# Scheduler slack for PE work in the gate, dt and SSD sections, a wider layer-1 embed staging buffer, and output stores moved to the ACT queue

A Trainium2 kernel in Tile, reviewed for correctness before it was run.

## The reference

~~~python
import jax
import jax.numpy as jnp
from jax import lax
import numpy as np
D_MODEL = 1024
BATCH = 1
SEQ = 512
DEPTH = 2
DEC_BATCH = 8
DEC_SEQ = 1
PAST_LEN = 4096
PAGE_SIZE = 128
D_PLE = 256
EPS = 1e-6
CONV_W = 4
D_A = D_MODEL
A_BLOCKS = 8
A_BLK = D_A // A_BLOCKS
LRU_C = 8.0
D_B = D_MODEL
HD_B = 64
H_B = D_B // HD_B
N_B = 128
G_B = 2
CONV_DIM_B = D_B + 2 * G_B * N_B
CHUNK_B = 128
D_C = 2 * D_MODEL
H_C = 16
DK_C = 128
DV_C = D_C // H_C
HK_C = H_C * DK_C
CHUNK_C = 64
SUB_C = 16
N_AB = (DEPTH + 1) // 2
N_C = DEPTH // 2
IN_AB = 2 * D_A + D_B + CONV_DIM_B + H_B
IN_C = 2 * HK_C + 2 * D_C
kernel_name = 'hybrid_rglru_ssd_hgrn2_decode_step'
F32 = jnp.float32
def rmsnorm(x, w):
    xf = x.astype(F32)
    y = xf * lax.rsqrt(jnp.mean(xf * xf, axis=-1, keepdims=True) + EPS)
    return (y * w.astype(F32)).astype(x.dtype)
def causal_conv(x, buf, w, b):
    L = x.shape[1]
    xp = jnp.concatenate([buf.astype(x.dtype), x], axis=1).astype(F32)
    w = w.astype(F32)
    y = b.astype(F32) + xp[:, 0:L] * w[0]
    for kk in range(1, CONV_W):
        y = y + xp[:, kk:kk + L] * w[kk]
    return y, xp[:, L:].astype(x.dtype)
def rg_lru(x, h0, w_r, b_r, w_i, b_i, lam):
    Bsz, L, _ = x.shape
    xb = x.reshape(Bsz, L, A_BLOCKS, A_BLK)
    r = jax.nn.sigmoid(jnp.einsum('blkc,kcd->blkd', xb, w_r.astype(F32)).reshape(Bsz, L, D_A) + b_r.astype(F32))
    gi = jax.nn.sigmoid(jnp.einsum('blkc,kcd->blkd', xb, w_i.astype(F32)).reshape(Bsz, L, D_A) + b_i.astype(F32))
    log_a = -LRU_C * r * jax.nn.softplus(-lam.astype(F32))
    a = jnp.exp(log_a)
    u = jnp.sqrt(-jnp.expm1(2.0 * log_a)) * (gi * x)
    def combine(lhs, rhs):
        a1, b1 = lhs
        a2, b2 = rhs
        return a1 * a2, a2 * b1 + b2
    a_cum, h_part = lax.associative_scan(combine, (a, u), axis=1)
    h = h_part + a_cum * h0.astype(F32)[:, None]
    return h, h[:, -1]
def ssd_scan(x, dt, a_neg, bm, cm, s0):
    Bsz, L = x.shape[:2]
    qc = CHUNK_B if L >= CHUNK_B else L
    lp = -(-L // qc) * qc
    nc = lp // qc
    hg = H_B // G_B
    def padt(t):
        return jnp.pad(t, [(0, 0), (0, lp - L)] + [(0, 0)] * (t.ndim - 2))
    xc = padt(x).reshape(Bsz, nc, qc, G_B, hg, HD_B)
    dtc = padt(dt).reshape(Bsz, nc, qc, G_B, hg)
    bc = padt(bm).reshape(Bsz, nc, qc, G_B, N_B)
    cc = padt(cm).reshape(Bsz, nc, qc, G_B, N_B)
    acs = jnp.cumsum(dtc * a_neg.reshape(G_B, hg), axis=2)
    tri = jnp.tril(jnp.ones((qc, qc), bool))
    seg = jnp.where(tri[:, :, None, None], acs[:, :, :, None] - acs[:, :, None], -jnp.inf)
    cb = jnp.einsum('bctgn,bcsgn->bctsg', cc, bc)
    wts = cb[..., None] * jnp.exp(seg) * dtc[:, :, None]
    y_diag = jnp.einsum('bctsgh,bcsghp->bctghp', wts, xc)
    a_last = acs[:, :, -1]
    st = jnp.einsum('bcsgn,bcsgh,bcsghp->bcghpn', bc, jnp.exp(a_last[:, :, None] - acs) * dtc, xc)
    def step(s, inp):
        st_c, al = inp
        return jnp.exp(al)[..., None, None] * s + st_c, s
    s_fin, s_start = lax.scan(step, s0.reshape(Bsz, G_B, hg, HD_B, N_B),
                              (st.transpose(1, 0, 2, 3, 4, 5), a_last.transpose(1, 0, 2, 3)))
    y_off = jnp.einsum('bctgn,cbghpn,bctgh->bctghp', cc, s_start, jnp.exp(acs))
    y = (y_diag + y_off).reshape(Bsz, lp, H_B, HD_B)[:, :L]
    return y, s_fin.reshape(Bsz, H_B, HD_B, N_B)
def hgrn2_scan(q, k, v, g, s0):
    Bsz, L = q.shape[:2]
    ss = SUB_C if L >= SUB_C else L
    qc = CHUNK_C if L >= CHUNK_C else -(-L // ss) * ss
    lp = -(-L // qc) * qc
    nc = lp // qc
    ns = qc // ss
    def chunks(t):
        t = jnp.pad(t, ((0, 0), (0, lp - L), (0, 0), (0, 0)))
        return t.reshape(Bsz, nc, ns, ss, H_C, t.shape[-1]).transpose(1, 0, 4, 2, 3, 5)
    tri = jnp.tril(jnp.ones((ss, ss), bool))
    off = jnp.tril(jnp.ones((ns, ns), bool), -1)
    eye = jnp.eye(ns, dtype=F32)
    def step(S, inp):
        qs, ks, vs, gs = inp
        bcum = jnp.cumsum(gs.reshape(Bsz, H_C, qc, DK_C), axis=2).reshape(Bsz, H_C, ns, ss, DK_C)
        b0 = bcum[:, :, :, :1] - gs[:, :, :, :1]
        o_inter = jnp.einsum('bhitk,bhkv->bhitv', qs * jnp.exp(bcum), S)
        q_t = qs * jnp.exp(bcum - b0)
        e_off = jnp.where(off[:, :, None, None], b0[:, :, :, None] - bcum[:, :, None], -jnp.inf)
        a_off = jnp.einsum('bhitk,bhijsk->bhijts', q_t, ks[:, :, None] * jnp.exp(e_off))
        e_diag = jnp.where(tri[:, :, None], bcum[:, :, :, :, None] - bcum[:, :, :, None], -jnp.inf)
        a_diag = jnp.einsum('bhitk,bhisk,bhitsk->bhits', qs, ks, jnp.exp(e_diag))
        a_all = a_off + eye[:, :, None, None] * a_diag[:, :, :, None]
        o_intra = jnp.einsum('bhijts,bhjsv->bhitv', a_all, vs)
        b_last = bcum[:, :, -1, -1]
        k_dec = ks * jnp.exp(b_last[:, :, None, None] - bcum)
        S_new = jnp.exp(b_last)[..., None] * S + jnp.einsum('bhisk,bhisv->bhkv', k_dec, vs)
        return S_new, o_inter + o_intra
    S_fin, o = lax.scan(step, s0.astype(F32), (chunks(q), chunks(k), chunks(v), chunks(g)))
    o = o.transpose(1, 0, 3, 4, 2, 5).reshape(Bsz, lp, H_C, DV_C)[:, :L]
    return o, S_fin
def per_layer_embed(h, p, w_proj, w_gate):
    gate = jax.nn.sigmoid((h @ w_gate).astype(F32))
    return h + (gate * (p @ w_proj).astype(F32)).astype(h.dtype)
def layer_ab(h, p, s_ah, s_ac, s_bs, s_bc, norm_w, w_in, a_conv_w, a_conv_b, a_w_r, a_b_r, a_w_i, a_b_i,
             a_lam, b_conv_w, b_conv_b, b_dt_bias, b_a_log, b_d, b_norm_w, w_out, ple_w, ple_g):
    Bsz, L, _ = h.shape
    u = rmsnorm(h, norm_w) @ w_in
    a_x, a_gate, b_z, b_xbc, b_dt = jnp.split(
        u, [D_A, 2 * D_A, 2 * D_A + D_B, 2 * D_A + D_B + CONV_DIM_B], axis=-1)
    a_xc, new_ac = causal_conv(a_x, s_ac, a_conv_w, a_conv_b)
    a_y, new_ah = rg_lru(a_xc, s_ah, a_w_r, a_b_r, a_w_i, a_b_i, a_lam)
    a_out = a_y * jax.nn.silu(a_gate.astype(F32))
    xbc, new_bc = causal_conv(b_xbc, s_bc, b_conv_w, b_conv_b)
    xbc = jax.nn.silu(xbc)
    bx, bb, bcm = jnp.split(xbc, [D_B, D_B + G_B * N_B], axis=-1)
    dt = jax.nn.softplus(b_dt.astype(F32) + b_dt_bias.astype(F32))
    a_neg = -jnp.exp(b_a_log.astype(F32))
    bx4 = bx.reshape(Bsz, L, H_B, HD_B)
    y, new_bs = ssd_scan(bx4, dt, a_neg, bb.reshape(Bsz, L, G_B, N_B), bcm.reshape(Bsz, L, G_B, N_B),
                         s_bs.astype(F32))
    y = (y + b_d.astype(F32)[:, None] * bx4).reshape(Bsz, L, D_B) * jax.nn.silu(b_z.astype(F32))
    yg = y.reshape(Bsz, L, G_B, D_B // G_B)
    yg = yg * lax.rsqrt(jnp.mean(yg * yg, axis=-1, keepdims=True) + EPS)
    b_out = yg.reshape(Bsz, L, D_B) * b_norm_w.astype(F32)
    mix = jnp.concatenate([a_out, b_out], axis=-1).astype(h.dtype) @ w_out
    h = h + mix
    h = per_layer_embed(h, p, ple_w, ple_g)
    return h, new_ah, new_ac, new_bs, new_bc
def layer_c(h, p, s_c, lb, norm_w, w_in, c_norm_w, w_out, ple_w, ple_g):
    Bsz, L, _ = h.shape
    u = rmsnorm(h, norm_w) @ w_in
    q, fx, v, gate = jnp.split(u, [HK_C, 2 * HK_C, 2 * HK_C + D_C], axis=-1)
    fx = fx.astype(F32)
    g = jnp.logaddexp(jnp.log(lb), jnp.log1p(-lb) + jax.nn.log_sigmoid(fx))
    k = (1.0 - lb) * jax.nn.sigmoid(-fx)
    shp = (Bsz, L, H_C, DK_C)
    o, new_c = hgrn2_scan(q.astype(F32).reshape(shp) * (DK_C ** -0.5), k.reshape(shp),
                          v.astype(F32).reshape(Bsz, L, H_C, DV_C), g.reshape(shp), s_c)
    o = o * lax.rsqrt(jnp.mean(o * o, axis=-1, keepdims=True) + EPS)
    o = o.reshape(Bsz, L, D_C) * c_norm_w.astype(F32) * jax.nn.silu(gate.astype(F32))
    h = h + o.astype(h.dtype) @ w_out
    h = per_layer_embed(h, p, ple_w, ple_g)
    return h, new_c
def setup_inputs(seed: int = 0) -> dict:
    key = jax.random.key(seed)
    ks = jax.random.split(key, 40)
    def nrm(k, shape, s):
        return s * jax.random.normal(k, shape, F32)
    a0 = jax.random.uniform(ks[15], (N_AB, D_A), F32, 0.9, 0.999)
    sa = a0 ** (1.0 / LRU_C)
    a_lam = jnp.log(sa) - jnp.log1p(-sa)
    dt0 = jnp.exp(jax.random.uniform(ks[18], (N_AB, H_B), F32, np.log(1e-3), np.log(0.1)))
    b_dt_bias = dt0 + jnp.log(-jnp.expm1(-dt0))
    b_a_log = jnp.log(jax.random.uniform(ks[19], (N_AB, H_B), F32, 1.0, 16.0))
    return {
        'x_prompt': nrm(ks[0], (BATCH, SEQ, D_MODEL), 1.0),
        'x_sample': nrm(ks[1], (DEC_BATCH, DEC_SEQ, D_MODEL), 1.0),
        'p_prompt': nrm(ks[2], (DEPTH, BATCH, SEQ, D_PLE), 1.0),
        'p_sample': nrm(ks[3], (DEPTH, DEC_BATCH, DEC_SEQ, D_PLE), 1.0),
        'state_a_h': nrm(ks[4], (N_AB, DEC_BATCH, D_A), 0.5),
        'state_a_conv': nrm(ks[5], (N_AB, DEC_BATCH, CONV_W - 1, D_A), 1.0),
        'state_b_ssm': nrm(ks[6], (N_AB, DEC_BATCH, H_B, HD_B, N_B), 0.3),
        'state_b_conv': nrm(ks[7], (N_AB, DEC_BATCH, CONV_W - 1, CONV_DIM_B), 1.0),
        'state_c': nrm(ks[8], (N_C, DEC_BATCH, H_C, DK_C, DV_C), 0.3),
        'norm_w': 1.0 + nrm(ks[9], (DEPTH, D_MODEL), 0.02),
        'norm_f': 1.0 + nrm(ks[10], (D_MODEL,), 0.02),
        'ab_w_in': nrm(ks[11], (N_AB, D_MODEL, IN_AB), D_MODEL ** -0.5),
        'a_conv_w': nrm(ks[12], (N_AB, CONV_W, D_A), 0.5),
        'a_conv_b': nrm(ks[13], (N_AB, D_A), 0.01),
        'a_w_r': nrm(ks[14], (N_AB, A_BLOCKS, A_BLK, A_BLK), A_BLK ** -0.5),
        'a_b_r': nrm(ks[16], (N_AB, D_A), 0.01),
        'a_w_i': nrm(ks[17], (N_AB, A_BLOCKS, A_BLK, A_BLK), A_BLK ** -0.5),
        'a_b_i': nrm(ks[20], (N_AB, D_A), 0.01),
        'a_lam': a_lam,
        'b_conv_w': nrm(ks[21], (N_AB, CONV_W, CONV_DIM_B), 0.5),
        'b_conv_b': nrm(ks[22], (N_AB, CONV_DIM_B), 0.01),
        'b_dt_bias': b_dt_bias,
        'b_a_log': b_a_log,
        'b_d': 1.0 + nrm(ks[23], (N_AB, H_B), 0.02),
        'b_norm_w': 1.0 + nrm(ks[24], (N_AB, D_B), 0.02),
        'ab_w_out': nrm(ks[25], (N_AB, D_A + D_B, D_MODEL), (D_A + D_B) ** -0.5),
        'c_w_in': nrm(ks[26], (N_C, D_MODEL, IN_C), D_MODEL ** -0.5),
        'c_lb': nrm(ks[27], (DEPTH, HK_C), 0.1),
        'c_norm_w': 1.0 + nrm(ks[28], (N_C, D_C), 0.02),
        'c_w_out': nrm(ks[29], (N_C, D_C, D_MODEL), D_C ** -0.5),
        'ple_proj': nrm(ks[30], (DEPTH, D_PLE, D_MODEL), D_PLE ** -0.5),
        'ple_gate': nrm(ks[31], (DEPTH, D_MODEL, D_MODEL), D_MODEL ** -0.5),
    }
def reference(x_prompt, x_sample, p_prompt, p_sample, state_a_h, state_a_conv, state_b_ssm, state_b_conv,
              state_c, norm_w, norm_f, ab_w_in, a_conv_w, a_conv_b, a_w_r, a_b_r, a_w_i, a_b_i, a_lam,
              b_conv_w, b_conv_b, b_dt_bias, b_a_log, b_d, b_norm_w, ab_w_out, c_w_in, c_lb, c_norm_w,
              c_w_out, ple_proj, ple_gate):
    lb_tab = jnp.cumsum(jax.nn.softmax(c_lb.astype(F32), axis=0), axis=0)
    lb_tab = lb_tab - lb_tab[:1]
    bp = x_prompt.shape[0]
    hp, hs = x_prompt, x_sample
    ah_p, ac_p, bs_p, bc_p, c_p = [], [], [], [], []
    ah_s, ac_s, bs_s, bc_s, c_s = [], [], [], [], []
    for i in range(DEPTH):
        j = i // 2
        if i % 2 == 0:
            w = (norm_w[i], ab_w_in[j], a_conv_w[j], a_conv_b[j], a_w_r[j], a_b_r[j], a_w_i[j], a_b_i[j],
                 a_lam[j], b_conv_w[j], b_conv_b[j], b_dt_bias[j], b_a_log[j], b_d[j], b_norm_w[j],
                 ab_w_out[j], ple_proj[i], ple_gate[i])
            hp, s1, s2, s3, s4 = layer_ab(
                hp, p_prompt[i], jnp.zeros((bp, D_A), F32), jnp.zeros((bp, CONV_W - 1, D_A), x_prompt.dtype),
                jnp.zeros((bp, H_B, HD_B, N_B), F32), jnp.zeros((bp, CONV_W - 1, CONV_DIM_B), x_prompt.dtype), *w)
            ah_p.append(s1); ac_p.append(s2); bs_p.append(s3); bc_p.append(s4)
            hs, s1, s2, s3, s4 = layer_ab(hs, p_sample[i], state_a_h[j], state_a_conv[j], state_b_ssm[j],
                                          state_b_conv[j], *w)
            ah_s.append(s1); ac_s.append(s2); bs_s.append(s3); bc_s.append(s4)
        else:
            lb = lb_tab[i]
            w = (norm_w[i], c_w_in[j], c_norm_w[j], c_w_out[j], ple_proj[i], ple_gate[i])
            hp, s1 = layer_c(hp, p_prompt[i], jnp.zeros((bp, H_C, DK_C, DV_C), F32), lb, *w)
            c_p.append(s1)
            hs, s1 = layer_c(hs, p_sample[i], state_c[j], lb, *w)
            c_s.append(s1)
    y_prompt = rmsnorm(hp, norm_f)
    y_sample = rmsnorm(hs, norm_f)
    return (y_prompt, y_sample,
            jnp.stack(ah_p), jnp.stack(ac_p), jnp.stack(bs_p), jnp.stack(bc_p), jnp.stack(c_p),
            jnp.stack(ah_s), jnp.stack(ac_s), jnp.stack(bs_s), jnp.stack(bc_s), jnp.stack(c_s))
_drawn_inputs = setup_inputs
def setup_inputs(seed=0):
    import zlib
    import numpy as np
    out = dict(_drawn_inputs(seed))
    spreads = {}
    factors = {'norm_f': 8.314,
     'a_b_r': 24.327,
     'a_b_i': 8.0,
     'b_conv_b': 3.873,
     'b_d': 30.01,
     'b_norm_w': 4.371,
     'c_norm_w': 24.372}
    for name, (base, spread) in spreads.items():
        noise = np.random.default_rng([zlib.crc32(name.encode()), seed]).standard_normal(out[name].shape)
        drawn = base * np.exp(spread * noise) if base else spread * noise
        out[name] = jnp.asarray(drawn.astype(out[name].dtype))
    for name, factor in factors.items():
        out[name] = (out[name] * factor).astype(out[name].dtype)
    return out
~~~

## The kernel before

This version passed the check below.

Parts that the change does not touch are left out, as marked.

~~~python
import heapq
import math
from collections import defaultdict
from contextlib import ExitStack, contextmanager
import concourse.bass as bass
import concourse.tile as tile
from concourse import mybir
from concourse.masks import make_identity
from concourse._compat import with_exitstack
F32 = mybir.dt.float32
F32R = mybir.dt.float32r
U32 = mybir.dt.uint32
I32 = mybir.dt.int32
AF = mybir.ActivationFunctionType
ALU = mybir.AluOpType
AX = mybir.AxisListType
SBUF = bass.MemoryType.SB
PSUM = bass.MemoryType.PSUM
DRAM = bass.MemoryType.DRAM
MUL, ADD, SUB, MAX, MIN = ALU.mult, ALU.add, ALU.subtract, ALU.max, ALU.min
T = 512
NS = 8
N = T + NS
HN = N // 2
D = 1024
KT = D // 128
NH = 16
CH = 128
NCH = T // CH
EPS = 1e-6
LN2 = math.log(2.0)
LB_FAST = math.exp(-1.1)
LEV = [64, 32, 16, 8, 4, 2, 1]
SETS = {"E": "exp_and_others", "L": "natural_log", "S": "sigmoid_and_others", "Q": "sqrt_and_others"}
IN_SET = {AF.Exp: "E", AF.Tanh: "ES", AF.Ln: "L", AF.Sqrt: "Q", AF.Sigmoid: "S"}
SYNC = 0.12
PATIENCE = 3.26
ROW = 1 << 24
SPLIT_AHEAD, LOAD_AHEAD = 1.67, 11.54
MARGIN = 38.78
HOLD_DVE, HOLD_ACT, HOLD_POOL, URGENT = 0.6, 0, 0.6, 30.0
# ... lines 42 to 62 left out
COST = {
# ... lines 64 to 80 left out
class View:
# ... lines 82 to 87 left out
    def __getitem__(self, idx):
        idx = idx if isinstance(idx, tuple) else (idx,)
        off, dims = self.off, []
        for i, (s, n) in enumerate(self.dims):
            x = idx[i] if i < len(idx) else slice(None)
            if isinstance(x, slice):
                lo, hi, st = x.indices(n)
                off += lo * s
                dims.append((s * st, max(0, (hi - lo + st - 1) // st)))
            else:
                off += (x % n) * s
        return self._new(off, dims, ("__getitem__", (idx,), {}))
    def rearrange(self, pattern, **sizes):
        def parse(side):
            out, group = [], None
            for tok in side.replace("(", " ( ").replace(")", " ) ").split():
                if tok == "(":
                    group = []
                elif tok == ")":
                    out.append(group)
                    group = None
                elif group is not None:
                    group.append(tok)
                else:
# ... lines 112 to 142 left out
            return 0, 1, self.off, self.off + 1 + sum(s * (n - 1) for s, n in self.dims)
        r, lo = divmod(self.off, ROW)
        return (r, r + self.dims[0][1], lo, lo + 1 + sum(s * (n - 1) for s, n in self.dims[1:]))
    def resolve(self):
        ap = self.buf.real
        for name, a, k in self.chain:
            ap = getattr(ap, name)(*a, **k)
        return ap
def _meet(a, b):
    return a[2] < b[3] and b[2] < a[3] and a[0] < b[1] and b[0] < a[1]
class Op:
    def __init__(self, plan, prio, i):
        self.plan, self.prio, self.i = plan, prio, i
        self.forms, self.preds, self.soft, self.succ, self.bufs = {}, {}, {}, [], {}
        self.size, self.cols, self.wait, self.ready, self.taken, self.main = 0, 0.0, 0, 0.0, None, False
        self.pinned = plan.pinned
class Plan:
    def __init__(self, engines, pools, banks):
        self.engines, self.pools, self.banks = engines, pools, banks
        self.ops, self.slots, self.pos, self.open, self.gate = [], defaultdict(list), 0.0, None, None
        self.shift, self.rate, self.pinned = 0.0, 0.0, False
    def tile(self, pool, shape, dt, tag, name, bufs=1, space=SBUF):
        s = self.slots[pool, tag]
        born = None
        if tag != "ax" and len(s) >= bufs:
            born = self.barrier(s[-bufs].used)
            s[-bufs].dead = name
        b = Buf(pool, list(shape), dt, tag, name, bufs, space, born)
        if tag != "ax":
            s.append(b)
        dims, st = [], 1
        for n in reversed(shape[1:]):
            dims.append((st, n))
            st *= n
        dims.append((st if space == DRAM else ROW, shape[0]))
        return View(b, 0, dims[::-1], dt, ())
    def barrier(self, preds):
        op = Op(self, 0.0, len(self.ops))
        self.ops.append(op)
        op.preds.update((p, 0) for p in preds if p.plan is self)
        return op
    @contextmanager
    def side(self, start=0.0, rate=0.0, pinned=False):
        keep = self.shift, self.rate, self.pinned
        self.shift, self.rate, self.pinned = start, rate, pinned
        yield
        self.shift, self.rate, self.pinned = keep
    @contextmanager
    def together(self, *views):
        self.gate = self.barrier([o for v in views for box, o, w in v.buf.acc if w and _meet(box, v.box())])
        yield
        self.gate = None
    @contextmanager
    def block(self, main=False):
        self.open = Op(self, self.pos + self.shift, 0)
        self.open.forms["pe"] = [[], 0.0, None]
        self.open.main = main
        self.open.ins, self.open.outs = [], []
        yield
        op, self.open = self.open, None
        op.forms["pe"][1] /= 2400.0
        self.add(op, op.ins, op.outs)
    def record(self, *forms):
        op = self.open or Op(self, self.pos + self.shift, 0)
        for eng, name, a, k in forms:
            outs = [k["out"] if "out" in k else a[0]]
            if _is_ap(k.get("accum_out")):
                outs.append(k["accum_out"])
            ins = [v for v in list(a) + list(k.values()) if _is_ap(v) and not any(v is o for o in outs)]
            if name == "dma_start":
                op.size = 4 * max(v.shape[0] * _free(v) for v in ins + outs)
                op.forms[eng] = ([(name, a, k)], 0.0, None)
            elif eng == "pe":
                c = COST[eng][name](_free(outs[0]), a, k)
                op.cols += min(c, _free(outs[0]) * (4 if name == "matmul" and ins[0].dtype != F32R else 2)) * ins[0].shape[0] / 128.0
                if self.open:
                    op.forms[eng][0].append((name, a, k))
                    op.forms[eng][1] += c
                    op.ins += ins
                    op.outs += outs
                else:
                    op.forms[eng] = ([(name, a, k)], c / 2400.0, None)
            else:
                func = a[2] if eng == "act" and name == "activation" and a[2] in IN_SET else None
                op.forms[eng] = ([(name, a, k)], COST[eng][name](_free(outs[0]), a, k), func)
        if op is not self.open:
            self.add(op, ins, outs)
    def add(self, op, ins, outs):
        op.i = len(self.ops)
        self.ops.append(op)
        self.shift += self.rate * (next(iter(op.forms.values()))[1] + 0.1)
        if self.gate:
            op.preds[self.gate] = 0
        for w, views in ((False, ins), (True, outs)):
            for v in views:
                if not isinstance(v, View):
                    continue
                b = v.buf
                assert not b.dead, (b.name, b.dead)
                op.bufs[b] = 0
                if b.born and b.born.plan is self:
                    op.preds[b.born] = 0
                box = r0, r1, lo, hi = v.box()
                keep = []
                for e in b.acc:
                    (p0, p1, l, h), o, wr = e
                    if o.plan is not self:
                        continue
                    if _meet(e[0], box) and o is not op and (w or wr):
                        op.preds[o] = 0
                        if w and r0 <= p0 and p1 <= r1 and lo <= l and h <= hi:
                            continue
                    keep.append(e)
                keep.append((box, op, w))
                b.acc = keep
                if not b.used or b.used[-1] is not op:
                    b.used.append(op)
    def hold_banks(self):
        first = {}
        for op in self.ops:
            for b in op.bufs:
                if b.tag == "ax":
                    p = first.setdefault(b, op)
                    p.soft.update((q, 0) for q in op.preds if q.i < p.i and q not in p.preds)
    def urgency(self):
        late = [math.inf] * len(self.ops)
        for op in reversed(self.ops):
            t = late[op.i]
            if op.main:
                t = min(t, op.prio)
            if op.forms and not (op.main or op.pinned):
                op.prio = min(op.prio, t - MARGIN)
            for p in op.preds:
                late[p.i] = min(late[p.i], t)
    def order(self):
        self.urgency()
        self.hold_banks()
        for op in self.ops:
# ... lines 281 to 283 left out
            for p in op.soft:
                p.succ.append((op, False))
            for b in op.bufs:
                b.left += 1
        avail, pend = {e: [] for e in COST}, {e: [] for e in COST}
        clk = dict.fromkeys(COST, 0.0)
        clk.update(pool=1.2, act=1.3, pe=1.2, dve=0.9)
        bus, cols, lanes = 0.0, defaultdict(float), defaultdict(list)
        banks = [(0.0, t) for t in self.banks]
        table, seq, end = "E", [], 0.0
        def release(op, t):
            todo = [(op, t)]
            while todo:
                p, t_ = todo.pop()
                for s, hard in p.succ:
                    if hard:
                        s.ready = max(s.ready, t_ + (SYNC if p.forms and not ("pe" in p.forms and "pe" in s.forms) else 0))
                    s.wait -= 1
                    if not s.wait:
                        offer(s, todo)
        def offer(s, todo):
            if not s.forms:
                todo.append((s, s.ready))
            for e in s.forms:
                heapq.heappush(pend[e], (s.ready, s.i, s))
        for op in self.ops:
            if not op.wait:
                todo = []
                offer(op, todo)
                if todo:
                    release(op, 0.0)
        def need(op):
            return [b for b in op.bufs if b.tag == "ax" and b.bank is None]
        def pick(e, t):
            p, av = pend[e], avail[e]
            while p and (p[0][0] <= t or p[0][2].taken):
                op = heapq.heappop(p)[2]
                if not op.taken:
                    heapq.heappush(av, (op.prio, op.i, op))
            nxt = p[0][0] if p else math.inf
            skipped, got, first = [], None, None
            while av:
                x = heapq.heappop(av)
                op = x[2]
                if op.taken:
                    continue
                n = need(op) if e == "pe" else ()
                if n:
                    free = sorted(f for f, _ in banks)
                    if len(free) < len(n) or free[len(n) - 1] > t:
# ... lines 334 to 336 left out
                        continue
                func = op.forms[e][2]
                if func and table not in IN_SET[func]:
                    if first is None and t - op.ready < PATIENCE:
                        first = x
                        skipped.append(x)
                        continue
                    if first is not None:
                        skipped.append(x)
                        continue
                got = x
                break
            if got is None and first is not None:
                skipped.remove(first)
                got = first
            for x in skipped:
                heapq.heappush(av, x)
            if got:
                heapq.heappush(av, got)
                hold = {"dve": HOLD_DVE, "act": HOLD_ACT, "pool": HOLD_POOL}.get(e)
                if hold:
                    w = t + hold * got[2].forms[e][1]
                    soon = [r for r, _, q in p if r < w and not q.taken and q.prio < got[0] - URGENT]
                    if soon:
                        return None, min(soon)
                return got[2], t
            return None, nxt
        left = sum(bool(op.forms) for op in self.ops)
        while left:
            best = None
# ... lines 367 to 410 left out
    def issue(self):
        table = "E"
        self.engines["act"].preload_act_table_set(SETS[table])
        for op in self.order():
            for b in op.bufs:
                if b.real is None:
                    tag = b.bank if b.tag == "ax" else b.tag
                    b.real = self.pools[b.pool].tile(b.shape, b.dt, tag=tag, name=b.name, bufs=b.bufs)
# ... lines 419 to 427 left out
class Engine:
    def __init__(self, plans, key):
        self._plans, self._key = plans, key
    def __getattr__(self, name):
        return lambda *a, **k: self._plans[-1].record((self._key, name, a, k))
GATE_LATE, GATE_RATE, LRU_LATE, DT_LATE = -0.77, 1.03, 13.0, -5.19
SSD_LATE, SSD_C, SSD_G, SSD_RATE = -5.66, 3.04, 5.84, 0.14
SMP_LATE, SMP_J, SMP_RATE, WARM = 3.93, 14.61, 0.0, 8
GW_LATE, W1, B_LATE, CONV_LATE = -2.04, 3.31, 8.71, 19.59
V_LATE, DECAY_LATE, SAMPLE_LATE, HEAD_LATE = 6.67, 0.0, 2.75, -9.44
HEAD_I, HEAD_RATE, N1_LATE = 6.15, 0.14, -61.78
@with_exitstack
def hybrid_decode_step_kernel(ctx: ExitStack, tc: tile.TileContext, I, O, mode="both"):
# ... lines 441 to 443 left out
    def open_pool(name, bufs=1, **kw):
        pools[name] = ctx.enter_context(tc.tile_pool(name=name, bufs=bufs, **kw))
# ... lines 446 to 452 left out
    lay = tc.tile_pool(name="lay", bufs=1)
# ... lines 454 to 458 left out
    def new(pool_, shape, tag, name, bufs=1, dt=F32):
        return plans[-1].tile(pool_, shape, dt, tag, name, bufs, {"psm": PSUM, "psa": PSUM, "drp": DRAM}.get(pool_, SBUF))
# ... lines 461 to 485 left out
    def scaled(out, in_, s):
        plans[-1].record(("act", "activation", (out, in_, AF.Copy), {"scale": s}),
                         ("dve", "tensor_scalar", (), {"out": out, "in0": in_, "scalar1": s, "scalar2": None, "op0": MUL}))
    def slot(tag, name, shape=None, dt=F32):
        return new("lay", shape or [128, KT, N], tag, name, dt=dt)
    def ltile(shape, name, dt=F32):
# ... lines 492 to 524 left out
    XBC = [8, 10, 0, 1, 2, 3, 4, 5, 6, 7, 9, 11]
# ... lines 526 to 621 left out
    ident.buf.real = pools["cst"].tile([128, 128], F32, tag="ident", name="ident", bufs=1)
# ... lines 623 to 663 left out
    def rsqrt_mean(dst, src, n, width):
        ts(dst, src, 1.0 / n, MUL, EPS, ADD)
        pool.tensor_tensor(out=dst, in0=dst, in1=nhalf[:, :width], op=ALU.pow)
    xnh = new("big", [128, KT, N], "p0", "xnh", dt=F32R)
    xnl = new("big", [128, KT, N], "p1", "xnl", dt=F32R)
    ss = ctile([128, 8], "ss")
    def scale_split(src, w, R, xh, xl, name):
        for j in range(8):
# ... lines 672 to 674 left out
            tt(xl[:, j], t, xh[:, j].bitcast(F32), SUB)
    x_d = new("drp", [KT, 128, N], "x_d", "x_d")
    xT = slot("acy", "xT")
    def norm0():
        params(1, NR2)
        psr = grab("R0")
        with side(-56.0, pinned=True):
            pe.transpose(psx[:, :64], xsq, ident[:64, :64])
            dve.tensor_copy(xT[:, :, T:], psx[:, :64].rearrange("p (b k) -> p k b", k=KT))
        for i in (0, 1, 4, 2, 3):
            n = 128 if i < 4 else NS
            x = xt[:, i, :] if i < 4 else xs8
            s_ = ss[:n, i:i + 1]
            with side(-60.0, pinned=True):
                act.activation(sqt.rearrange("p a n -> p (a n)")[:n, :D], x, AF.Square, accum_out=s_)
                ts(s_, s_, 1.0 / D, MUL, EPS, ADD)
                pool.tensor_tensor(out=s_, in0=s_, in1=nhalf[:n, :1], op=ALU.pow)
                R = psr[:, i * 128:(i + 1) * 128] if i < 4 else psx[:, 64:72]
                pe.matmul(R, lhsT=bc(s_, [n, 128]), rhs=ident[:n, :n], start=True, stop=True)
                copy(acc1[:, i * 128:i * 128 + n], R)
            if i < 4:
                with side(-58.0, pinned=True):
                    for b in range(2):
                        ps = grab(f"xT{i}{b}")
                        with block():
                            for j in range(4):
                                f = (b * 4 + j) * 128
                                pe.transpose(ps[:, j * 128:(j + 1) * 128], x[:, f:f + 128], ident)
                        copy(xT[:, b * 4:(b + 1) * 4, i * 128:(i + 1) * 128], ps.rearrange("p (j t) -> p j t", j=4))
        scale_split(xT, 0, acc1, xnh, xnl, "n0")
        with side(2.0, pinned=True):
            params(0, NR1)
        for j in range(8):
            with side(4.0 + 2.0 * j, pinned=True):
                sp.dma_start(out=x_d[j], in_=xT[:, j])
    pl_d = [new("drp", [KT, 128, N], f"pl{i}", f"pl{i}_d") for i in range(2)]
    def embed(layer, PP, stg):
        def mk(j):
            def f(ps):
                s = stg[:, j % 4 * N:(j % 4 + 1) * N]
                copy(halves(s), ps520(ps))
                sp.dma_start(out=pl_d[layer][j], in_=s)
            return f
        for j in range(8):
            u, m = (sec["proj1"] + j // 4, j % 4) if layer else (sec["proj0"] + j // 2, j % 2) if j < 4 else (sec["proj0b"], j - 4)
            project(u, m, PP, [0, 1], mk(j), f"pl{layer}{j}")
    bcs = slot("bc", "bcs", [128, 4160])
    wg = bcs[:, :2048].rearrange("p (a k d) -> p a k d", a=2, k=8)
    BC = bcs[:, :4 * N].rearrange("p (t n) -> p t n", t=4)
    btok = bcs[:, 4 * N:4 * N + 1024].rearrange("p (c g n) -> p c g n", c=4, g=2)
    RW = T + 3 + NS
    raws = [bcs[:, 3104 + i * RW:3104 + (i + 1) * RW] for i in range(2)]
    LCa, LCb = ltile([128, 11, 8], "LCa"), ltile([128, 11, 12], "LCb")
    sconv = slot("xa", "sconv", [128, 4160])
    SCa = htmp[:, 1024:1216].rearrange("p (b k t) -> p b k t", b=NS, k=3)
    SCb = htmp[:, 1216:1504].rearrange("p (b k t) -> p b k t", b=NS, k=3)
    AH0 = ltile([128, NS, 8], "AH0")
    dtw = htmp[:, 3968:4096].rearrange("p (k c) -> p k c", k=KT)
    dtws = ltile([128, KT, 2 * NH], "dtws", F32R)
    hb = ltile([128, 3, NH], "hb")
    dcol = ltile([128, 8], "dcol")
# ... lines 736 to 837 left out
    with side(-61.0, pinned=True):
        split_unit(sec["proj0b"], pp0[:, 2080:3104], pp0[:, 3104:4128])
    wax = slot("w", "wax", [128, 4160], F32R)
    for i in range(2):
        with side(-59.0 + 2.0 * i, pinned=True):
            split_unit(sec["ax"] + i, wax[:, i * 2048:i * 2048 + 1024], wax[:, i * 2048 + 1024:i * 2048 + 2048])
    with side(-10.0):
        norm0()
    with side(0.0):
        first_loads()
    with plans[-1].together(xnl[:, 3]):
        with side(12.0):
            buffers()
# ... lines 851 to 855 left out
    XN = (xnh, xnl)
    embed(0, PP0, htmp[:, 1888:3968])
    def conv(raw, dst, w3, w2, w1, w0, b):
        act.activation(dst, raw[:, 3:3 + T], AF.Identity, scale=w3, bias=b)
        for s, w in ((2, w2), (1, w1), (0, w0)):
            stt(dst, raw[:, s:s + T], w, dst, MUL, ADD)
    def evac_raw(ps, i, lc):
# ... lines 863 to 865 left out
        return raw
    xa, lt = slot("xa", "xa"), slot("z", "lt")
    gw = slot("bx", "gw", [128, 4160], F32R)[:, :4096].rearrange("p (s a k d) -> p s a k d", s=2, a=2, k=8)
    with side(GW_LATE, pinned=True):
        for k in range(0, 8, 4):
            for a in range(2):
# ... lines 872 to 874 left out
    def gates(j):
        nonlocal lr, lg
        if lr is None:
            lr, lg = slot("w", "lr"), slot("acy", "lg")
        xg = new("cst", [128, 2, N], "misc", f"xg{j}", dt=F32R)
        copy(xg[:, 0], xa[:, j])
        tt(xg[:, 1], xa[:, j], xg[:, 0].bitcast(F32), SUB)
        for a, dst, b in ((0, lr, 0), (1, lg, 8)):
            ps = [grab(f"g{j}{b}{h}") for h in range(2)]
# ... lines 884 to 890 left out
        fn(lt[:, j], lr[:, j], AF.Tanh, scale=nc4[:, j:j + 1], bias=nc4[:, j:j + 1])
        stt(lg[:, j], lg[:, j], 1.0, xa[:, j], ADD, MUL)
        fn(lr[:, j], lr[:, j], AF.Exp, scale=c4[:, j:j + 1], bias=c4[:, j:j + 1])
        vtmp = new("cst", [128, N], "sgt", f"vtmp{j}", 2)
        act.activation(vtmp, lr[:, j], AF.Square)
        stt(lt[:, j], vtmp, 1.0, lt[:, j], ADD, MUL)
    def evac_ax(j):
        def f(ps):
            raw = evac_raw(ps, j, LCa[:, :, j])
            conv(raw, xa[:, j, :T], P1(24 + j), P1(16 + j), P1(8 + j), P1(j), P1(32 + j))
            s = xa[:, j, T:]
            ts(s, LCa[:, 3:, j], P1(24 + j), MUL, P1(32 + j), ADD, pool)
            for k in (2, 1, 0):
                stt(s, SCa[:, :, k, j], P1(8 * k + j), s, MUL, ADD)
            for i in () if j == 0 else (0, 1) if j == 1 else (j,):
                with side(GATE_LATE, GATE_RATE):
                    gates(i)
        return f
    ahs = ltile([128, 9, 8], "ahs")
    def lru(j0):
        js = range(j0, j0 + 4)
        with plans[-1].together(*[lt[:, j] for j in js]):
            for j in js:
                fn(lt[:, j], lt[:, j], AF.Sqrt, scale=0.25, bias=tiny)
        for j in js:
            a, u, h_ = lr[:, j], lg[:, j], xa[:, j]
            tt(u, u, lt[:, j], MUL)
            dve.tensor_tensor_scan(out=h_[:, :T], data0=a[:, :T], data1=u[:, :T], initial=0.0, op0=MUL, op1=ADD)
            tt(h_[:, T:], a[:, T:], AH0[:, :, j], MUL, pool)
            tt(h_[:, T:], h_[:, T:], u[:, T:], ADD, pool)
            pool.tensor_copy(ahs[:, :, j], h_[:, T - 1:])
# ... lines 922 to 966 left out
    def dt_project():
        ps = [grab(f"dt{h_}") for h_ in range(2)]
        with block():
            for k in range(KT):
                for x in (xnh, xnl):
                    for h_ in range(2):
                        pe.matmul(ps[h_][:2 * NH, :HN], lhsT=dtws[:, k, :], rhs=x[:, k, h_ * HN:(h_ + 1) * HN],
                                  start=(k == 0 and x is xnh), stop=(k == KT - 1 and x is xnl))
        dth = htmp[:2 * NH, 1888:1888 + N]
        for h_ in range(2):
# ... lines 977 to 985 left out
    def ssd_start():
        dt_project()
        act.activation(dt_z, dt_raw, AF.Abs)
        fn(dt_z, dt_z, AF.Exp, scale=-1.0)
        lg_ = log1p_of(dt_z, 80, 0)
# ... lines 991 to 1009 left out
        fn(edt, edt, AF.Exp)
        fn(eal, alast, AF.Exp)
        sp.dma_start(out=acsT_d, in_=acsT)
        sp.dma_start(out=sdt_d, in_=sdt.rearrange("h a b -> h (a b)"))
        for e in range(2):
            sp.dma_start(out=sfm[e * 64:(e + 1) * 64].rearrange("p j a b -> p j (a b)"),
                         in_=sdt_d.rearrange("(j e) c -> e j c", e=2)[e].partition_broadcast(64))
    project_both([(sec["ax"] + j, 0, evac_ax(j), f"ax{j}") for j in range(2)], XN, K8)
    for j in range(2, 8):
        project(sec["ax"] + j, 0, XN, K8, evac_ax(j), f"ax{j}")
        if j == 3:
            with side(LRU_LATE):
                lru(0)
    with side(LRU_LATE):
        lru(4)
    with side(DT_LATE):
        ssd_start()
        lru_out()
    bx = slot("bx", "bx")
    for i in range(12):
        project(sec["xbc"] + i, 0, XN, K8, evac_xbc(i), f"xbc{XBC[i]}")
        with side(3.0):
            if i == 1:
                silu_samples(8, 1)
                silu_samples(10, 1)
            if i == 5:
                silu_samples(0, 4)
            if i == 9:
                silu_samples(4, 4)
            if i == 11:
                silu_samples(9, 1)
                silu_samples(11, 1)
    acy, wsl, smp = slot("acy", "acy", [128, 4160]), slot("w", "wsl", [128, 4160]), slot("z", "smp", [128, 4160])
    def load_acs(g, c):
        sp.dma_start(out=acy[:, g * 1024:(g + 1) * 1024].rearrange("p (h t) -> p h t", h=8),
# ... lines 1045 to 1125 left out
    def ssd_sample(j):
# ... lines 1127 to 1133 left out
        prod = prods[p]
        with side(plans[-1].shift - 10.0):
            sp.dma_start(out=s, in_=sin[j])
        for b in range(NS):
# ... lines 1138 to 1142 left out
        for b in range(NS):
            act.activation(prod[:, b], prod[:, b], AF.Copy, accum_out=smp_y[:, j, b:b + 1])
        stt(bx[:, j, T:], bx[:, j, T:], dcol[:, j:j + 1], smp_y[:, j, :], MUL, ADD)
    def evac_ag(j):
        def f(ps):
            sg = new("cst", [128, N], "sgt", f"sga{j}", 2)
            fn(halves(sg), ps520(ps), AF.Tanh, scale=0.5)
            stt(halves(sg), halves(sg), 1.0, ps520(ps), ADD, MUL)
            stt(xa[:, j], sg, 0.5, xa[:, j], MUL, MUL)
        return f
    zs = new("big", [128, KT, N], "h", "zs")
    def evac_z(j):
        def f(ps):
            z = halves(zs[:, j])
            fn(z, ps520(ps), AF.Tanh, scale=0.5)
            stt(z, z, 1.0, ps520(ps), ADD, MUL)
        return f
    for c in range(NCH):
        for g in range(2):
            with side(SSD_LATE + c * SSD_C + g * SSD_G, SSD_RATE):
                ssd_chunk(g, c)
    for g in range(2):
        with side(SSD_LATE + NCH * SSD_C):
            ssd_state(g)
        with side(SMP_LATE + g * 4 * SMP_J):
            smp_start(g)
        for j in range(g * 4, g * 4 + 4):
            with side(SMP_LATE + j * SMP_J, SMP_RATE):
                ssd_sample(j)
    for j in range(4):
        project(sec["z"] + j, 0, XN, K8, evac_z(j), f"z{j}")
    for j in range(8):
        project(sec["ag"] + j, 0, XN, K8, evac_ag(j), f"ag{j}")
    for j in range(4, 8):
        project(sec["z1"] + j - 4, 0, XN, K8, evac_z(j), f"z{j}")
    aoh = new("big", [128, KT, N], "p0", "aoh", dt=F32R)
    aol = new("big", [128, KT, N], "p1", "aol", dt=F32R)
    TB = N // 5
    rt = ltile([5, TB], "rt")
# ... lines 1182 to 1206 left out
    def b_norm(g):
        for j in range(4):
            f = g * 4 + j
            stt(bx[:, f], bx[:, f], 0.5, zs[:, f], MUL, MUL)
            if j == 0:
                act.activation(acc1, bx[:, f], AF.Square)
            else:
                act.activation(sqt[:, j % 2], bx[:, f], AF.Square)
                tt(acc1, acc1, sqt[:, j % 2], ADD)
        row_rstd(acc1, acc1, 512, f"bn{g}", True)
# ... lines 1217 to 1221 left out
    for j in range(8):
        copy(aoh[:, j], xa[:, j])
        tt(aol[:, j], xa[:, j], aoh[:, j].bitcast(F32), SUB)
    boh, bol = slot("w", "boh", dt=F32R), slot("acy", "bol", dt=F32R)
    for g in range(2):
        with side(B_LATE + 10.0 * g):
# ... lines 1228 to 1237 left out
    for j in range(8):
        project(sec["out0a"] + j, 0, (aoh, aol), K8, evac_oa(j), f"oa{j}")
    h = new("big", [128, KT, N], "h", "h")
    hph, hpl = slot("bx", "hph", dt=F32R), slot("bc", "hpl", dt=F32R)
    def add_split(src, hh, hl):
        def mk(j):
# ... lines 1244 to 1250 left out
    for j in range(8):
        project(sec["out0b"] + j, 0, (boh, bol), K8, ev(j), f"ob{j}")
    pl0 = slot("z", "pl0")
    sp.dma_start(out=pl0, in_=pl_d[0].rearrange("k p n -> p k n"))
    pk1 = slot("acy", "pk1", [128, 4160])
    load_p(pk1[:, :1024], pk1[:NS, 1024:1280], 1)
    def conv_states():
# ... lines 1258 to 1281 left out
    def sq_acc(j):
        if j == 0:
            act.activation(acc1, h[:, j], AF.Square)
        else:
            act.activation(sqt[:, j % 2], h[:, j], AF.Square)
            tt(acc1, acc1, sqt[:, j % 2], ADD)
    ev = evac_pg(pl0, sq_acc)
    for j in range(8):
        project(sec["pg0"] + j, 0, (hph, hpl), K8, ev(j), f"pg0{j}")
    xh1 = new("big", [128, KT, N], "p0", "xh1", dt=F32R)
    xl1 = new("big", [128, KT, N], "p1", "xl1", dt=F32R)
    XN = (xh1, xl1)
    h_d = new("drp", [KT, 128, N], "h_d", "h_d")
    def norm1(name):
        row_rstd(acc1, acc1, D, name, False)
        scale_split(h, 8, acc1, xh1, xl1, name)
    with side(N1_LATE, pinned=True):
        norm1("n1")
    with side(CONV_LATE):
        conv_states()
    pp1 = slot("w", "pp1", [128, 4160], F32R)
    embed(1, split_p(pk1[:, :1024], pk1[:NS, 1024:1280], pp1[:, :4 * N].rearrange("p (k n) -> p k n", k=4), 1),
          slot("xa", "plt1", [128, 4 * N]))
    split_unit(sec["f0"], pp1[:, 2080:3104], pp1[:, 3104:4128])
    if mode == "both":
        for j in range(8):
            with side(15.0 + 5.0 * j, pinned=True):
                sp.dma_start(out=h_d[j], in_=h[:, j])
    vsd = new("drp", [8, 64, 128], "vsd", "vsd")
    st_in, st_out = I["state_c"][0], O["c_s"][0]
    def c4v(ap):
        return ap.rearrange("p (c t) -> p c t", c=NCH)
    def add_to_h(j):
        def f(ps):
            tt(halves(h[:, j]), halves(h[:, j]), ps520(ps), ADD)
        return f
    def layer1_fast():
        NO = 8
        A = None
        B, C, E = (slot(t, n, [128, 4160]) for t, n in (("acy", "l1b"), ("xa", "l1c"), ("z", "l1d")))
        oh, ol = slot("bx", "oh", dt=F32R), slot("bc", "ol", dt=F32R)
        smask = E[:, 2048:2560]
        pool.memset(smask, 1.0)
# ... lines 1325 to 1337 left out
        H = [{} for _ in range(NH)]
        def evac_f(hd):
            def f(ps):
                nonlocal A
                d, p = H[hd], hd % 2
                if A is None:
                    A = slot("w", "l1a", [128, 4160])
# ... lines 1345 to 1402 left out
        def head(hd):
# ... lines 1404 to 1423 left out
            S = E[:, 1024 + p * T:1024 + (p + 1) * T]
# ... lines 1425 to 1517 left out
    def layer1_any():
# ... lines 1519 to 1535 left out
        H = {}
# ... lines 1537 to 1573 left out
        def head(hd):
# ... lines 1575 to 1628 left out
            S = row("S", f"rS{hd}", 1, T)
# ... lines 1630 to 1685 left out
    def layer1_end(pl1, ytk, ytk4, keep, pre):
# ... lines 1687 to 1691 left out
        for j in range(2, 8):
            t, o = keep[j // 2 - 1], j % 2 * 2048
            with side((j - 2) * 2.67, pinned=True):
                split_unit(u0 + j, t[:, o:o + 1024], t[:, o + 1024:o + 2048])
        xh, xl = XN
        HALVES = ((slice(0, 256), (0, 1)), (slice(256, N), (2, 3, 4)))
        def t0(i):
            return i * 128 if i < 4 else N - 128
        def evac(half, j, ps, psr):
# ... lines 1701 to 1707 left out
            sq = acc1[:, sl] if j == 0 else sqt[:, j % 2, sl]
            act.activation(sq, h[:, j, sl], AF.Square)
            if 0 < j < 7:
                tt(acc1[:, sl], acc1[:, sl], sq, ADD)
# ... lines 1712 to 1727 left out
            if half:
                copy(ytk4[96:, j * 128:(j + 1) * 128], fs[96:, :128])
        for half, (sl, blocks) in enumerate(HALVES):
            psr = grab(f"ssf{half}")
            n, c0, nb = sl.stop - sl.start, blocks[0], len(blocks)
            for j in range(8):
                u = u0 + j
                hw, lw = split_of[u]
                ps = mmps(f"pg1{j}{half}")
                for k in range(8):
                    with block(True):
                        for i, (w, x) in enumerate(((hw, xh), (hw, xl), (lw, xh))):
                            pe.matmul(ps[:, 0, :n], lhsT=w[:, k, :], rhs=x[:, k, sl],
                                      start=(k == 0 and i == 0), stop=(k == 7 and i == 2))
                    plans[-1].pos += 0.334
                evac(half, j, ps, psr)
            stt(ss[:, c0:c0 + nb], psr[:, 8 + c0:8 + c0 + nb], 1.0 / D, ss[:, c0:c0 + nb], MUL, ADD)
            for i in blocks:
                pool.tensor_tensor(out=ss[:, i:i + 1], in0=ss[:, i:i + 1], in1=nhalf[:, :1], op=ALU.pow)
            for i in blocks[:2]:
                for c in range(0, D, 512):
                    y = ytk[:, i, c:c + 512]
                    scaled(y, y, ss[:, i:i + 1])
                    sp.dma_start(out=O["y_p"][0, i * 128:(i + 1) * 128, c:c + 512], in_=y)
        scaled(ytk4[96:], ytk4[96:], ss[96:, 4:5])
        sp.dma_start(out=O["y_s"].rearrange("b o d -> (b o) d"), in_=ytk4[120:])
    layer1_fast()
    layer1_end(slot("xa", "pl1"), slot("w", "ytk", [128, 4160])[:, :4 * D].rearrange("p (i d) -> p i d", i=4),
               new("cst", [128, D], "misc", "ytk4"),
               [slot(t, f"keep_{t}", [128, 4160], F32R) for t in ("acy", "z", "bx")], "")
    plans[-1].issue()
    lay.__exit__(None, None, None)
    manual.__exit__(None, None, None)
    if mode == "both":
        rv = nc.values_load(flag.buf.real, min_val=0, max_val=1)
        with tc.If(rv == 0):
            with tc.manual_schedule():
                for part in range(2):
                    with tc.tile_pool(name=f"arm{part}", bufs=1) as p_:
                        pools["arm"] = p_
                        plans.append(Plan(engines, pools, plans[0].banks))
                        if part == 0:
                            sp.dma_start(out=h, in_=h_d.rearrange("k p n -> p k n"))
# ... lines 1771 to 1774 left out
                        else:
                            layer1_end(new("arm", [128, KT, N], "pl1", "rpl1"), new("arm", [128, 4, D], "ytk", "rytk"),
                                       new("cst", [128, D], "misc", "rytk4"),
                                       [new("arm", [128, 4096], f"keep{i}", f"rkeep{i}", dt=F32R) for i in range(3)], "r")
                        plans[-1].issue()
_INS = ["x_prompt", "x_sample", "p_prompt", "p_sample", "state_a_h", "state_a_conv", "state_b_ssm", "state_b_conv",
        "state_c", "norm_w", "norm_f", "ab_w_in", "a_conv_w", "a_conv_b", "a_w_r", "a_b_r", "a_w_i", "a_b_i", "a_lam",
        "b_conv_w", "b_conv_b", "b_dt_bias", "b_a_log", "b_d", "b_norm_w", "ab_w_out", "c_w_in", "c_lb", "c_norm_w",
        "c_w_out", "ple_proj", "ple_gate"]
_OUTS = [("y_p", (1, 512, 1024)), ("y_s", (8, 1, 1024)), ("ah_p", (1, 1, 1024)), ("ac_p", (1, 1, 3, 1024)),
# ... lines 1785 to 1787 left out
def kernel(**inputs):
    import numpy as _np
    import concourse.bacc as _bacc
    from concourse.bass_utils import run_bass_kernel_spmd as _run
    nc = _bacc.Bacc("TRN2", target_bir_lowering=False, num_devices=1)
    arrays, ins, outs = {}, {}, {}
    for name in _INS:
        a = _np.ascontiguousarray(inputs[name])
        arrays[f"in_{name}_dram"] = a
        ins[name] = nc.dram_tensor(f"in_{name}_dram", a.shape, mybir.dt.from_np(a.dtype), kind="ExternalInput").ap()
    for i, (name, shape) in enumerate(_OUTS):
        outs[name] = nc.dram_tensor(f"out_{i}_dram", shape, F32, kind="ExternalOutput").ap()
# ... lines 1800 to 1804 left out
~~~

## The change

The list scheduler gains a per-section slack, set with `later(spare)`. It treats PE work fed by another engine as ready a little later than modelled, so that the in-order PE queue does not stall when a side result is late. The gates, dt/SSD start and SSD chunk sections use 0.5, 4.0 and 1.0. The layer-1 embed gets eight staging pieces instead of four, so no evacuation waits for an earlier store. The last `y_p` piece and `y_s` are issued from the ACT queue, so the final stores do not queue behind one another on SP.

~~~diff
--- before.py
+++ after.py
@@ -154,14 +154,14 @@
     def __init__(self, plan, prio, i):
         self.plan, self.prio, self.i = plan, prio, i
         self.forms, self.preds, self.soft, self.succ, self.bufs = {}, {}, {}, [], {}
         self.size, self.cols, self.wait, self.ready, self.taken, self.main = 0, 0.0, 0, 0.0, None, False
-        self.pinned = plan.pinned
+        self.pinned, self.spare = plan.pinned, plan.spare
 class Plan:
     def __init__(self, engines, pools, banks):
         self.engines, self.pools, self.banks = engines, pools, banks
         self.ops, self.slots, self.pos, self.open, self.gate = [], defaultdict(list), 0.0, None, None
-        self.shift, self.rate, self.pinned = 0.0, 0.0, False
+        self.shift, self.rate, self.pinned, self.spare = 0.0, 0.0, False, 0.0
     def tile(self, pool, shape, dt, tag, name, bufs=1, space=SBUF):
         s = self.slots[pool, tag]
         born = None
         if tag != "ax" and len(s) >= bufs:
@@ -186,8 +186,13 @@
         keep = self.shift, self.rate, self.pinned
         self.shift, self.rate, self.pinned = start, rate, pinned
         yield
         self.shift, self.rate, self.pinned = keep
+    @contextmanager
+    def later(self, spare):
+        keep, self.spare = self.spare, spare
+        yield
+        self.spare = keep
     @contextmanager
     def together(self, *views):
         self.gate = self.barrier([o for v in views for box, o, w in v.buf.acc if w and _meet(box, v.box())])
         yield
@@ -296,9 +301,12 @@
             while todo:
                 p, t_ = todo.pop()
                 for s, hard in p.succ:
                     if hard:
-                        s.ready = max(s.ready, t_ + (SYNC if p.forms and not ("pe" in p.forms and "pe" in s.forms) else 0))
+                        lag = SYNC if p.forms and not ("pe" in p.forms and "pe" in s.forms) else 0
+                        if "pe" in s.forms and p.taken != "pe":
+                            lag += s.spare
+                        s.ready = max(s.ready, t_ + lag)
                     s.wait -= 1
                     if not s.wait:
                         offer(s, todo)
         def offer(s, todo):
@@ -710,9 +718,10 @@
     pl_d = [new("drp", [KT, 128, N], f"pl{i}", f"pl{i}_d") for i in range(2)]
     def embed(layer, PP, stg):
         def mk(j):
             def f(ps):
-                s = stg[:, j % 4 * N:(j % 4 + 1) * N]
+                i = j % (stg.shape[1] // N)
+                s = stg[:, i * N:(i + 1) * N]
                 copy(halves(s), ps520(ps))
                 sp.dma_start(out=pl_d[layer][j], in_=s)
             return f
         for j in range(8):
@@ -902,9 +911,9 @@
             ts(s, LCa[:, 3:, j], P1(24 + j), MUL, P1(32 + j), ADD, pool)
             for k in (2, 1, 0):
                 stt(s, SCa[:, :, k, j], P1(8 * k + j), s, MUL, ADD)
             for i in () if j == 0 else (0, 1) if j == 1 else (j,):
-                with side(GATE_LATE, GATE_RATE):
+                with side(GATE_LATE, GATE_RATE), plans[-1].later(0.5):
                     gates(i)
         return f
     ahs = ltile([128, 9, 8], "ahs")
     def lru(j0):
@@ -1021,9 +1030,9 @@
             with side(LRU_LATE):
                 lru(0)
     with side(LRU_LATE):
         lru(4)
-    with side(DT_LATE):
+    with side(DT_LATE), plans[-1].later(4.0):
         ssd_start()
         lru_out()
     bx = slot("bx", "bx")
     for i in range(12):
@@ -1158,9 +1167,9 @@
             stt(z, z, 1.0, ps520(ps), ADD, MUL)
         return f
     for c in range(NCH):
         for g in range(2):
-            with side(SSD_LATE + c * SSD_C + g * SSD_G, SSD_RATE):
+            with side(SSD_LATE + c * SSD_C + g * SSD_G, SSD_RATE), plans[-1].later(1.0):
                 ssd_chunk(g, c)
     for g in range(2):
         with side(SSD_LATE + NCH * SSD_C):
             ssd_state(g)
@@ -1300,9 +1309,9 @@
     with side(CONV_LATE):
         conv_states()
     pp1 = slot("w", "pp1", [128, 4160], F32R)
     embed(1, split_p(pk1[:, :1024], pk1[:NS, 1024:1280], pp1[:, :4 * N].rearrange("p (k n) -> p k n", k=4), 1),
-          slot("xa", "plt1", [128, 4 * N]))
+          slot("xa", "plt1", [128, KT * N]))
     split_unit(sec["f0"], pp1[:, 2080:3104], pp1[:, 3104:4128])
     if mode == "both":
         for j in range(8):
             with side(15.0 + 5.0 * j, pinned=True):
@@ -1747,11 +1756,11 @@
             for i in blocks[:2]:
                 for c in range(0, D, 512):
                     y = ytk[:, i, c:c + 512]
                     scaled(y, y, ss[:, i:i + 1])
-                    sp.dma_start(out=O["y_p"][0, i * 128:(i + 1) * 128, c:c + 512], in_=y)
+                    (act if i == 3 and c else sp).dma_start(out=O["y_p"][0, i * 128:(i + 1) * 128, c:c + 512], in_=y)
         scaled(ytk4[96:], ytk4[96:], ss[96:, 4:5])
-        sp.dma_start(out=O["y_s"].rearrange("b o d -> (b o) d"), in_=ytk4[120:])
+        act.dma_start(out=O["y_s"].rearrange("b o d -> (b o) d"), in_=ytk4[120:])
     layer1_fast()
     layer1_end(slot("xa", "pl1"), slot("w", "ytk", [128, 4160])[:, :4 * D].rearrange("p (i d) -> p i d", i=4),
                new("cst", [128, D], "misc", "ytk4"),
                [slot(t, f"keep_{t}", [128, 4160], F32R) for t in ("acy", "z", "bx")], "")
~~~

## The check

The check is the build for the chip, then a run in the instruction-level simulator with its race detector on. The run must end, and the outputs must be finite and agree with the reference within bounds. The ways it can end:

A. it passes
B. a data race: two accesses to the same memory (SBUF, PSUM or DRAM) that nothing orders, a PSUM bank conflict among them
C. a semaphore race: a wait that different increments can meet, or an increment or clear that is not ordered with a wait and can change what the wait sees
D. deadlock or hang: instructions wait on each other for ever, whether the build finds the cycle, the simulator stops, or the run times out
E. NaN or inf turns up in an output or on the way
F. wrong values: finite, but they differ from the reference by more than the check allows
G. a read of memory that was never written or still holds another tile's data, or an access out of bounds
H. the build refuses the kernel: no space, an operand or instruction that the hardware rules do not allow, or a check of the builder such as low-precision accumulation
I. the chip stops the program with an error

## The review, before the run

**Scheduler slack.** `spare` is set in `Plan.__init__` before any `Op` exists, and every `Op` copies it, barriers and open blocks included. The fallback arm builds new `Plan` objects, whose value is 0.0. `later` saves and restores only `spare`, and `side` only its own three fields, so combining them in one `with` is safe.

In `release`, the slack is added only under `if hard` and only raises `s.ready`. `s.wait` is still decremented once per edge, and `offer` still runs only at zero. `s.ready` is therefore final when pushed on `pend`, and the emitted sequence remains a topological order of the recorded dependencies.

`p.taken` is None for a barrier, so the slack also applies across barriers. If `taken` held something other than the engine key, the slack would also land on PE-to-PE edges. That would cost time but not correctness.

**What a new order could expose.**
- Semaphores are generated from the real accesses in emitted order. Each engine runs a subsequence of one linear order, so a moved instruction cannot form a cycle of data waits.
- PSUM banks are taken at an op's first use, and `hold_banks` makes that op wait for the earlier predecessors of every later user. Delaying readiness changes which buffers hold banks together. A stall would need several holders that each wait, directly or through other ops, on an op which itself needs a bank. `gates` grabs two banks per gate, and `dt_project` grabs two inside one block. Neither visible shape has that form.
- Accumulation flags: the PSUM page says a starting matmul clears the written bits of its whole bank over the quadrants it writes. A group split over several ops and sharing a bank with another group would be order-sensitive. The visible multi-op group is the `pg1` loop, which uses its own `mmps` bank. The accumulating matmuls of `dt_project` are in a single block, hence contiguous on PE. The body of `ssd_chunk` is not shown.

**Staging.** N = 520.
- Layer 0 passes `htmp[:, 1888:3968]`, width 2080. 2080 // 520 = 4, so indices are as before and stop short of `dtw` at 3968.
- Layer 1 passes `[128, KT * N]` = 4160, giving eight pieces, and j = 7 ends at 4160 exactly.
- The `xa` tag already carries 4160-element tiles (`sconv`, `xa`, `l1c`), so the slot does not grow.
- Each piece is fully written by `copy(halves(s), ps520(ps))` before its `dma_start`, so nothing unwritten is read.
- The next tenant `l1c` is born behind `barrier(s[-bufs].used)`, which lists all eight copies and stores.

**ACT-queue stores.** `blocks[:2]` is (0, 1), then (2, 3), so `i == 3 and c` selects one store, block 3 at column 512. Every other `y_p` piece stays on SP, and the destinations remain disjoint.
- `record` handles `dma_start` before any `COST` lookup, for any engine key. It stores cost 0.0 and no table function, so `pick` accepts it for ACT.
- The store reads `y` or `ytk4[120:]` after `scaled`, and the dependency is recorded from the View. If ACT itself did the scaling, its DMA still needs a completion wait, which is generated.
- The DMA page says ACT and SP both issue through hardware descriptor generation onto the same 16 engines. These are plain same-dtype copies, so no rule is broken.
- Completion counting across two issuing queues is assigned by the framework, which gives each wait its own tick.
- The same stores appear in the fallback arm, where ACT already computes. With `c_lb` at scale 0.1, lb stays near 0.5, above `LB_FAST` of 0.333, so that arm should not run in the check.

**Numerics.** No operand, accumulation order or function changes. At most, a copy may move between ACT and DVE.

**Least trusted place.** The unseen selection loop in `order`, and the bank use of `ssd_chunk` under the new timing.

Chances: A 0.87, B 0.02, C 0.01, D 0.04, E 0.01, F 0.02, G 0.01, H 0.02, I 0.00.

Forecast: A

## The result

The version passed the check. It also gave the right result on a Trainium2 chip.

## Which parts matter

Each of these was run through the same check:

- the change without its part at lines 1304 to 1753 (from `slot("xa", "plt1", [128, 4 * N]))`) of the kernel before: passed the check

## Why

The added slack cannot lose or reorder a dependency. In `release` it is used only under `if hard`, and there `s.ready = max(s.ready, t_ + lag)` can only raise a time. The counter `s.wait -= 1` is unchanged, and `offer(s, todo)` runs only when it reaches zero, so the time is final before the op is pushed on `pend`. A new order is therefore still an order of the same recorded edges. Changing the count as well could have left an op offered too early or never, and raising `ready` only after the push would have left a stale time in the heap (neither was run).

The scoping is also sound. `later` saves and restores `spare` alone, and `side` restores its own three fields alone, so `with side(DT_LATE), plans[-1].later(4.0):` leaves neither value behind. An unrestored 4.0 would have added to the modelled ready time of PE ops recorded afterwards that are fed by another engine, outside the SSD chunks, which set 1.0. That is a matter of speed, unless bank pressure changed enough to stall the planner (not run).

PSUM banks are where a changed order can matter, because `need(op)` and `hold_banks` decide which groups hold banks together. The build and simulation ended, so this schedule finds a bank for every op. The run with the part at lines 1304 to 1753 left out also passed; by the line numbers that part takes in the wider staging and both ACT stores. The slack hunks remain in that run, so they pass without the other two edits. No run shows other nonzero slack values or a margin in banks.

The staging change is guarded by `i = j % (stg.shape[1] // N)`. With N = 520, layer 0 passes `htmp[:, 1888:3968]`, 2080 wide, so 2080 // 520 = 4 and the old indices stay. Layer 1 passes 4160, which gives 8, and the last piece ends at 4160. Writing `j % 8` for both layers would have broken layer 0: for j = 4 the slice would start at 2080, past the end of the view. `View.__getitem__` clamps with `x.indices(n)`, so the piece would be empty rather than refused there (not run).

The slot does not grow, since `sconv`, also under tag `xa`, is already `[128, 4160]`. The next tile of the tag is `l1c`, and `born = self.barrier(s[-bufs].used)` puts it behind every copy and store of `plt1`. With four pieces the reuse of a piece was ordered too, by the overlap test in `add`; the run without the wide staging agrees. The widening is thus not a correctness repair.

For the stores, `(act if i == 3 and c else sp)` picks one piece. `blocks[:2]` is (0, 1) and then (2, 3), and c is 0 or 512, so only block 3 at column 512 moves. The `y_s` store moves as well. Each store follows its `scaled` call in the recording, and `add` makes an edge from the write of `y` or `ytk4[96:]` to the read. Dropping that edge would let the planner emit the store ahead of `scaled`, and the DMA would then read values not yet scaled (not run). `record` tests `name == "dma_start"` before any cost lookup, so the ACT key needs no cost entry for it.

Not settled: the selection loop's treatment of a DMA on ACT is known only by its outcome. Nothing printed shows whether the check took the fallback arm, or whether any of the three edits saved time.

## On a chip

The version also gave the right result on a Trainium2 chip, so one chip run bears the simulator out. A simulator pass by itself leaves open how late side results really arrive at the PE queue, which the slack is an estimate of; that rests on the code's cost model, and no timing is shown.

## The review in hindsight

The forecast was right. The deciding step was the reading of `release`: the slack "only raises `s.ready`" while "`s.wait` is still decremented once per edge", so the emitted order still respects every recorded dependency. The staging arithmetic, 2080 // 520 = 4 and 4160 // 520 = 8, closed the index and overlap questions, and the count of `i == 3 and c` showed that one `y_p` piece moved.

The bank question was rightly left as the least trusted place; with the selection loop and the body of `ssd_chunk` not printed, it took a run to close it.

One sentence is incomplete: "At most, a copy may move between ACT and DVE." The multiplications made by `scaled` also have both an ACT and a DVE form and can move in the same way. That does not affect the conclusion.

## What to carry to other kernels

When a change alters only the modelled ready times of a list scheduler, check that dependency counts are untouched and that the time is final before the op is queued; then look at scarce slots such as PSUM banks, which a new order can hold differently. When a staging buffer is widened for one caller, work out the index range for every caller, and check the tag's slot size and the next tenant's barrier. When a store moves to another issuing queue, look for an explicit edge, with a wait on completion, from the last writer, and for one from the store to the next writer of its source.
